# Expert loop of the MoE phase: earlier token gathers through a private copy of the row scale, and a new place for the hidden transposes

A Trainium2 kernel in raw Bass, reviewed for correctness before it was run.

## The reference

~~~python
import math
import jax, jax.numpy as jnp
from jax import lax
import numpy as np
D_MODEL = 1024
BATCH = 1
SEQ = 1024
DEPTH = 1
DEC_BATCH = 8
DEC_SEQ = 1
PAST_LEN = 1024
PAGE_SIZE = 128
MIX_WIDTH = D_MODEL
ATTN_WIDTH = MIX_WIDTH // 2
POOL_WIDTH = MIX_WIDTH - ATTN_WIDTH
HEAD_DIM = 64
N_HEADS = ATTN_WIDTH // HEAD_DIM
SB_SCALE = 1.0 / math.sqrt(HEAD_DIM)
SB_BIAS_INIT = -6.0
Q_BLOCK = 128
POOL_WINDOWS = (2, 4, 8, 16)
N_POOL_GROUPS = len(POOL_WINDOWS)
POOL_GROUP_WIDTH = POOL_WIDTH // N_POOL_GROUPS
POOL_STATE = max(POOL_WINDOWS) - 1
N_EXPERT_GROUPS = 4
EXPERTS_PER_GROUP = 8
N_EXPERTS = N_EXPERT_GROUPS * EXPERTS_PER_GROUP
TOP_K = 2
EXPERT_HIDDEN = D_MODEL // 2
MOE_BLOCK = 128
PLE_DIM = 256
RMS_EPS = 1e-6
kernel_name = 'hymba_stickbreak_pool_hmoe_step'
def rmsnorm(x, g):
    xf = x.astype(jnp.float32)
    xf = xf * lax.rsqrt(jnp.mean(xf * xf, axis=-1, keepdims=True) + RMS_EPS)
    return (xf * g.astype(jnp.float32)).astype(x.dtype)
def project(x, g_mix, w_in, g_q, g_k):
    b, t, _ = x.shape
    z = rmsnorm(x, g_mix) @ w_in
    q = z[..., :ATTN_WIDTH].reshape(b, t, N_HEADS, HEAD_DIM)
    k = z[..., ATTN_WIDTH:2 * ATTN_WIDTH].reshape(b, t, N_HEADS, HEAD_DIM)
    v = z[..., 2 * ATTN_WIDTH:3 * ATTN_WIDTH].reshape(b, t, N_HEADS, HEAD_DIM)
    u = z[..., 3 * ATTN_WIDTH:]
    return rmsnorm(q, g_q), rmsnorm(k, g_k), v, u
def stick_breaking(q, k, v, q_pos, k_pos, bias):
    z = jnp.einsum('bqhd,bkhd->bhqk', q.astype(jnp.float32), k.astype(jnp.float32)) * SB_SCALE
    z = z + bias.astype(jnp.float32)[None, :, None, None]
    mask = k_pos[None, :] < q_pos[:, None]
    log_beta = jax.nn.log_sigmoid(z)
    log_keep = jnp.where(mask, jax.nn.log_sigmoid(-z), 0.0)
    later = lax.cumsum(log_keep, axis=3, reverse=True) - log_keep
    a = jnp.where(mask, jnp.exp(log_beta + later), 0.0)
    return jnp.einsum('bhqk,bkhd->bqhd', a, v.astype(jnp.float32)).astype(v.dtype)
def stick_breaking_prompt(q, k, v, bias):
    b, s, h, d = q.shape
    n_blk = s // Q_BLOCK
    k_pos = jnp.arange(s)
    def one_block(i):
        qb = lax.dynamic_slice_in_dim(q, i * Q_BLOCK, Q_BLOCK, axis=1)
        q_pos = i * Q_BLOCK + jnp.arange(Q_BLOCK)
        return stick_breaking(qb, k, v, q_pos, k_pos, bias)
    out = lax.map(one_block, jnp.arange(n_blk))
    return out.transpose(1, 0, 2, 3, 4).reshape(b, s, h, d)
def pool_mix(u_ext, n_new, start_pos, w_pool, s_pool):
    b, length, c = u_ext.shape
    p0 = length - n_new
    uf = u_ext.astype(jnp.float32)
    cs = jnp.concatenate([jnp.zeros((b, 1, c), jnp.float32), jnp.cumsum(uf, axis=1)], axis=1)
    rows = np.arange(p0, length)
    pos = start_pos + np.arange(n_new)
    end = cs[:, rows + 1]
    u_new = uf[:, p0:]
    outs = []
    for gi, w in enumerate(POOL_WINDOWS):
        sl = slice(gi * POOL_GROUP_WIDTH, (gi + 1) * POOL_GROUP_WIDTH)
        beg = cs[:, np.maximum(rows + 1 - w, 0), sl]
        cnt = jnp.asarray(np.minimum(pos + 1, w), jnp.float32)[None, :, None]
        outs.append((end[..., sl] - beg) / cnt - u_new[..., sl])
    pooled = jnp.stack(outs, axis=2)
    y = jnp.einsum('btgc,gcd->btgd', pooled, w_pool.astype(jnp.float32)).reshape(b, n_new, c)
    return (y * s_pool.astype(jnp.float32)).astype(u_ext.dtype)
def hier_moe(x, w_rg, b_rg, w_re, b_re, w_gate, w_up, w_down):
    n = x.shape[0]
    p_grp = jax.nn.softmax((x @ w_rg).astype(jnp.float32) + b_rg.astype(jnp.float32), axis=-1)
    g_w, g_id = lax.top_k(p_grp, 1)
    le = ((x @ w_re).astype(jnp.float32) + b_re.astype(jnp.float32)).reshape(n, N_EXPERT_GROUPS, EXPERTS_PER_GROUP)
    le = jnp.take_along_axis(le, g_id[:, :, None], axis=1)[:, 0]
    e_w, e_id = lax.top_k(jax.nn.softmax(le, axis=-1), TOP_K)
    gates = g_w * e_w / jnp.sum(e_w, axis=-1, keepdims=True)
    expert = (g_id * EXPERTS_PER_GROUP + e_id).reshape(-1).astype(jnp.int32)
    n_assign = n * TOP_K
    tok = jnp.repeat(jnp.arange(n, dtype=jnp.int32), TOP_K)
    gate_flat = gates.reshape(-1)
    order = jnp.argsort(expert)
    e_s, tok_s, g_s = expert[order], tok[order], gate_flat[order]
    counts = jnp.bincount(expert, length=N_EXPERTS)
    starts = jnp.cumsum(counts) - counts
    pcounts = (counts + MOE_BLOCK - 1) // MOE_BLOCK * MOE_BLOCK
    pends = jnp.cumsum(pcounts)
    pstarts = pends - pcounts
    dest = pstarts[e_s] + jnp.arange(n_assign) - starts[e_s]
    n_blk = (n_assign + N_EXPERTS * (MOE_BLOCK - 1) + MOE_BLOCK - 1) // MOE_BLOCK
    n_slots = n_blk * MOE_BLOCK
    slot_tok = jnp.full((n_slots,), n, jnp.int32).at[dest].set(tok_s)
    slot_gate = jnp.zeros((n_slots,), jnp.float32).at[dest].set(g_s)
    blk_e = jnp.minimum(jnp.searchsorted(pends, jnp.arange(n_blk) * MOE_BLOCK, side='right'), N_EXPERTS - 1)
    x_pad = jnp.concatenate([x, jnp.zeros((1, x.shape[1]), x.dtype)], axis=0)
    def run_block(args):
        tok_b, e = args
        xb = x_pad[tok_b]
        hid = jax.nn.silu(xb @ w_gate[e]) * (xb @ w_up[e])
        return hid @ w_down[e]
    y_slots = lax.map(run_block, (slot_tok.reshape(n_blk, MOE_BLOCK), blk_e)).reshape(n_slots, -1)
    y = jnp.zeros((n + 1, x.shape[1]), jnp.float32).at[slot_tok].add(y_slots.astype(jnp.float32) * slot_gate[:, None])
    return y[:n].astype(x.dtype)
def finish(h, attn, pool, p, w_out, g_ffn, w_rg, b_rg, w_re, b_re, w_gate, w_up, w_down, g_ple, w_ple_gate, w_ple_proj):
    b, t, _ = h.shape
    mixed = jnp.concatenate([attn.reshape(b, t, ATTN_WIDTH), pool.astype(attn.dtype)], axis=-1)
    h = h + mixed @ w_out
    m = rmsnorm(h, g_ffn).reshape(b * t, D_MODEL)
    h = h + hier_moe(m, w_rg, b_rg, w_re, b_re, w_gate, w_up, w_down).reshape(b, t, D_MODEL)
    gate = jax.nn.sigmoid((rmsnorm(h, g_ple) @ w_ple_gate).astype(jnp.float32))
    h = h + (gate * (p @ w_ple_proj).astype(jnp.float32)).astype(h.dtype)
    return h
def setup_inputs(seed: int = 0) -> dict:
    key = jax.random.key(seed)
    ks = jax.random.split(key, 32)
    f32 = jnp.float32
    def nrm(k, shape, scale=1.0):
        return jax.random.normal(k, shape, f32) * scale
    n_pages = PAST_LEN // PAGE_SIZE
    n_used = DEC_BATCH * n_pages
    n_phys = n_used + max(1, n_used // 4)
    page_table = jax.random.permutation(ks[0], n_phys)[:n_used].reshape(DEC_BATCH, n_pages).astype(jnp.int32)
    n_in = 3 * ATTN_WIDTH + POOL_WIDTH
    return {
        'x_prompt': nrm(ks[1], (BATCH, SEQ, D_MODEL)),
        'x_sample': nrm(ks[2], (DEC_BATCH, DEC_SEQ, D_MODEL)),
        'cache_k': nrm(ks[3], (DEPTH, n_phys, PAGE_SIZE, N_HEADS, HEAD_DIM)),
        'cache_v': nrm(ks[4], (DEPTH, n_phys, PAGE_SIZE, N_HEADS, HEAD_DIM)),
        'state_pool': nrm(ks[5], (DEPTH, DEC_BATCH, POOL_STATE, POOL_WIDTH)),
        'page_table': page_table,
        'p_prompt': nrm(ks[6], (DEPTH, BATCH, SEQ, PLE_DIM)),
        'p_sample': nrm(ks[7], (DEPTH, DEC_BATCH, DEC_SEQ, PLE_DIM)),
        'g_mix': 1.0 + nrm(ks[8], (DEPTH, D_MODEL), 0.05),
        'w_in': nrm(ks[9], (DEPTH, D_MODEL, n_in), D_MODEL ** -0.5),
        'g_q': 1.0 + nrm(ks[10], (DEPTH, HEAD_DIM), 0.05),
        'g_k': 1.0 + nrm(ks[11], (DEPTH, HEAD_DIM), 0.05),
        'b_sb': SB_BIAS_INIT + nrm(ks[26], (DEPTH, N_HEADS), 0.5),
        'w_pool': nrm(ks[12], (DEPTH, N_POOL_GROUPS, POOL_GROUP_WIDTH, POOL_GROUP_WIDTH), POOL_GROUP_WIDTH ** -0.5),
        's_pool': 1.0 + nrm(ks[13], (DEPTH, POOL_WIDTH), 0.1),
        'w_out': nrm(ks[14], (DEPTH, MIX_WIDTH, D_MODEL), MIX_WIDTH ** -0.5),
        'g_ffn': 1.0 + nrm(ks[15], (DEPTH, D_MODEL), 0.05),
        'w_router_group': nrm(ks[16], (DEPTH, D_MODEL, N_EXPERT_GROUPS), D_MODEL ** -0.5),
        'b_router_group': nrm(ks[17], (DEPTH, N_EXPERT_GROUPS), 0.01),
        'w_router_expert': nrm(ks[18], (DEPTH, D_MODEL, N_EXPERTS), D_MODEL ** -0.5),
        'b_router_expert': nrm(ks[19], (DEPTH, N_EXPERTS), 0.01),
        'w_gate': nrm(ks[20], (DEPTH, N_EXPERTS, D_MODEL, EXPERT_HIDDEN), D_MODEL ** -0.5),
        'w_up': nrm(ks[21], (DEPTH, N_EXPERTS, D_MODEL, EXPERT_HIDDEN), D_MODEL ** -0.5),
        'w_down': nrm(ks[22], (DEPTH, N_EXPERTS, EXPERT_HIDDEN, D_MODEL), EXPERT_HIDDEN ** -0.5),
        'g_ple': 1.0 + nrm(ks[23], (DEPTH, D_MODEL), 0.05),
        'w_ple_gate': nrm(ks[24], (DEPTH, D_MODEL, D_MODEL), D_MODEL ** -0.5),
        'w_ple_proj': nrm(ks[25], (DEPTH, PLE_DIM, D_MODEL), PLE_DIM ** -0.5),
    }
def reference(x_prompt, x_sample, cache_k, cache_v, state_pool, page_table, p_prompt, p_sample,
              g_mix, w_in, g_q, g_k, b_sb, w_pool, s_pool, w_out, g_ffn,
              w_router_group, b_router_group, w_router_expert, b_router_expert,
              w_gate, w_up, w_down, g_ple, w_ple_gate, w_ple_proj):
    n_pages = page_table.shape[1]
    past_len = n_pages * PAGE_SIZE
    dec_b, dec_t, _ = x_sample.shape
    hp, hs = x_prompt, x_sample
    kp_list, vp_list, pp_list, ks_list, vs_list, ps_list = [], [], [], [], [], []
    for i in range(DEPTH):
        tail = (w_out[i], g_ffn[i], w_router_group[i], b_router_group[i], w_router_expert[i], b_router_expert[i],
                w_gate[i], w_up[i], w_down[i], g_ple[i], w_ple_gate[i], w_ple_proj[i])
        q, k, v, u = project(hp, g_mix[i], w_in[i], g_q[i], g_k[i])
        attn = stick_breaking_prompt(q, k, v, b_sb[i])
        pool = pool_mix(u, u.shape[1], 0, w_pool[i], s_pool[i])
        hp = finish(hp, attn, pool, p_prompt[i], *tail)
        kp_list.append(k)
        vp_list.append(v)
        pp_list.append(u[:, -POOL_STATE:])
        q, k, v, u = project(hs, g_mix[i], w_in[i], g_q[i], g_k[i])
        k_past = cache_k[i][page_table].reshape(dec_b, past_len, N_HEADS, HEAD_DIM).astype(k.dtype)
        v_past = cache_v[i][page_table].reshape(dec_b, past_len, N_HEADS, HEAD_DIM).astype(v.dtype)
        k_all = jnp.concatenate([k_past, k], axis=1)
        v_all = jnp.concatenate([v_past, v], axis=1)
        attn = stick_breaking(q, k_all, v_all, past_len + jnp.arange(dec_t), jnp.arange(past_len + dec_t), b_sb[i])
        ext = jnp.concatenate([state_pool[i].astype(u.dtype), u], axis=1)
        pool = pool_mix(ext, dec_t, past_len, w_pool[i], s_pool[i])
        hs = finish(hs, attn, pool, p_sample[i], *tail)
        ks_list.append(k)
        vs_list.append(v)
        ps_list.append(ext[:, -POOL_STATE:])
    k_prompt = jnp.stack(kp_list)
    v_prompt = jnp.stack(vp_list)
    pool_prompt = jnp.stack(pp_list)
    k_sample = jnp.stack(ks_list)
    v_sample = jnp.stack(vs_list)
    pool_sample = jnp.stack(ps_list)
    return (hp, hs, k_prompt, v_prompt, pool_prompt, k_sample, v_sample, pool_sample)
_drawn_inputs = setup_inputs
def setup_inputs(seed=0):
    import zlib
    import numpy as np
    out = dict(_drawn_inputs(seed))
    spreads = {}
    factors = {'g_q': 6.446,
     'b_sb': 3.229,
     'b_router_group': 13.363,
     'b_router_expert': 4.141,
     'g_ple': 7.183}
    for name, (base, spread) in spreads.items():
        noise = np.random.default_rng([zlib.crc32(name.encode()), seed]).standard_normal(out[name].shape)
        drawn = base * np.exp(spread * noise) if base else spread * noise
        out[name] = __import__('jax').numpy.asarray(drawn.astype(out[name].dtype))
    for name, factor in factors.items():
        out[name] = (out[name] * factor).astype(out[name].dtype)
    return out
~~~

## The kernel before

This version passed the check below.

Parts that the change does not touch are left out, as marked.

~~~python
import numpy as np
import concourse.bass as bass
from concourse import mybir
from contextlib import ExitStack
F32 = mybir.dt.float32
F32R = mybir.dt.float32r
BF16 = mybir.dt.bfloat16
I32 = mybir.dt.int32
ALU = mybir.AluOpType
ACT = mybir.ActivationFunctionType
AX = mybir.AxisListType
P = 128
D = 1024
KD = D // P
SEQ, NS = 1024, 8
T_ALL = 1 + SEQ // P
ROWS = T_ALL * P
AW = 512
H, HD = 8, 64
NG, PW = 4, 128
WINDOWS = (2, 4, 8, 16)
STATE = 15
PAGES = 8
E_ALL, EG, EPG = 32, 4, 8
F = 512
KF = F // P
NR = EG + E_ALL
PLE = 256
EPS = 1e-6
SCALE = HD ** -0.5
N_OVER = (2 * (SEQ + NS) - 1) // P
N_BLK = E_ALL + N_OVER
CHUNK = 512
W_RING = 4
MW = D + 16
NONE = 100000.0
V_PREV, V_FIRST, V_CUR, V_STATE, V_NEW = range(5)
# ... lines 38 to 57 left out
def build(nc, A, O):
    ctx = ExitStack()
    def dram(name, shape, dt=F32):
        return nc.dram_tensor(name, shape, dt, kind="Internal").ap()
    def sb(stack, name, shape, dt=F32):
        return stack.enter_context(nc.sbuf_tensor(name, shape, dt))
    def pb(stack, name, cols=CHUNK):
        return stack.enter_context(nc.psum_tensor(name, [P, cols], F32))
    def sem(name):
        return ctx.enter_context(nc.semaphore(name))
# ... lines 68 to 70 left out
    with ctx:
# ... lines 72 to 97 left out
        PASSES = [(rnd, T) for rnd in range(2) for T in range(T_ALL)]
        NP = len(PASSES)
# ... lines 100 to 161 left out
        N_CONST = 5
        BURSTS = [(jj, bq) for jj in range(PAGES // 2) for bq in range(2)]
        QUADS = [(j, bq) for j in range(PAGES) for bq in range(2)]
        BURST_PASS = 2
        QUAD_PASS, QUADS_A_PASS = 11, 3
        def quads_of(i):
            return range(max(0, (i - QUAD_PASS) * QUADS_A_PASS), max(0, min(len(QUADS), (i - QUAD_PASS + 1) * QUADS_A_PASS)))
        with nc.Block() as block:
            @block.sync
            def _(sp):
                def load_xt(i):
                    T = PASSES[i][1]
# ... lines 174 to 195 left out
                def load_quad(n):
# ... lines 197 to 201 left out
                    for g in range(4):
                        page = page_of("cache_v", 4 * bq + g, j)
                        slot = w_raw[(n % 2) * 2 + g // 2][:, (g % 2) * AW:(g % 2 + 1) * AW]
                        sp.dma_start(slot, A["cache_v"][bass.ds(page, 1), :, :].rearrange("a p n -> (a p) n")).then_inc(s_vp[n % 2], 16)
                load_xt(0)
                sp.dma_start(cols[:], A["c_cols"]).then_inc(s_first, 16)
# ... lines 208 to 379 left out
            def _(act):
                def split_x_hi(i):
                    act.wait_ge(s_xt, 16 * (i + 1))
                    if i >= 2:
                        act.wait_ge(z_done, i - 1)
                    act.activation(x_hi[i % 2][:].rearrange("p k n -> p (k n)"), xt_raw[:], ACT.Copy).then_inc(xhi_ready, 1)
                def split_w_hi(rnd, k):
                    raw = w_first[k] if rnd == 0 else w_raw[k % W_RING][:]
                    act.wait_ge(s_wr[k], 16 * (rnd + 1))
                    if rnd == 1:
                        act.wait_ge(w_used, k + 1)
                    act.activation(w_hi[:, k, :], raw, ACT.Copy, scale=g_mix_c[:, k:k + 1]).then_inc(whi_ready, 1)
                def stats(T):
                    act.wait_ge(s_x, 16 * (T + 1))
# ... lines 394 to 398 left out
                def copy_z(T):
                    act.wait_ge(rx_ready, T + 1)
                    act.wait_ge(z_done, T + 1)
                    if T >= 2:
                        act.wait_ge(qkn_ready, T - 1)
                    act.activation(sq[T % 2], p_z[T % 2][:], ACT.Square, scale=rs1[:, T:T + 1]).then_inc(sq_ready, 1)
                    act.activation(z_qk[T % 2], p_z[T % 2][:], ACT.Copy, scale=rs1[:, T:T + 1]).then_inc(zqk_ready, 1)
                    act.wait_ge(var16, T + 1)
                    act.activation(st16[:, 1, :], st16[:, 0, :], ACT.Sqrt).then_inc(std16, 1)
                def copy_qkT(T):
                    act.wait_ge(qkt_done, T)
                    for half, out in enumerate((qT, kT)):
                        act.activation(out[:, :, (T - 1) * P:T * P], p_a[:, half * AW:(half + 1) * AW].rearrange("p (c n) -> p c n", n=P),
                                       ACT.Copy).then_inc(qkT_ready, 1)
                def copy_pooled(T):
                    act.wait_ge(pool_done, T + 1)
                    if T > 0:
                        act.wait_ge(py_done, T)
                    act.activation(pooledT[:].rearrange("p g n -> p (g n)"), p_pool, ACT.Copy).then_inc(pooledT_ready, 1)
                def copy_mixed(T):
                    act.wait_ge(py_done, T + 1)
# ... lines 420 to 429 left out
                for i, (rnd, T) in enumerate(PASSES):
# ... lines 431 to 441 left out
                    if i == T_ALL + 1:
                        act.wait_ge(scored, len(BURSTS))
                        act.activation(keep_d, p_b[:], ACT.Sigmoid, bias=nbs_c, scale=-SCALE).then_inc(d_step, 1)
                        act.activation(beta_d, p_b[:], ACT.Sigmoid, bias=pbs_c, scale=SCALE).then_inc(d_step, 1)
                    if i > T_ALL:
                        copy_pooled(i - T_ALL - 1)
                        if i == T_ALL + 1:
                            act.wait_ge(d_step, 4)
                            act.activation(wk[:].rearrange("p j n -> p (j n)"), p_b[:], ACT.Copy).then_inc(wk_ready, 1)
                            act.wait_ge(qkn_ready, T_ALL)
                        copy_mixed(i - T_ALL - 1)
# ... lines 453 to 576 left out
        GRP = 4
# ... lines 578 to 639 left out
        with nc.Block() as block:
# ... lines 641 to 647 left out
            def _(pool):
                for j in range(2):
                    pool.dma_start(x_r[j][:], A["x_all"][bass.ts(jobs[j], P), :]).then_inc(s_xr[j], 16)
                for what, arg in plan:
                    if what == "rows":
                        j = arg
                        T = jobs[j]
# ... lines 655 to 663 left out
            def _(pe):
                for what, arg in plan:
# ... lines 666 to 702 left out
                    elif what == "piece":
                        j, k = arg
                        T = jobs[j]
# ... lines 706 to 738 left out
            def _(act):
                for what, arg in plan:
# ... lines 741 to 754 left out
                    elif what == "turn":
# ... lines 756 to 759 left out
                        act.activation(aT[arg % 2][:].rearrange("p a b n -> p a (b n)")[:, :, 0:w],
                                       p_at[:].rearrange("p (a n) -> p a n", a=2)[:, :, 0:w], ACT.Copy).then_inc(at_copied, 1)
                    elif what == "attn":
                        act.wait_ge(o_done, max(n for n in range(len(units)) if units[n][0] == arg) + 1)
                        if arg >= 3:
                            act.wait_ge(w_done, fills[jobs.index(arg - 2), "h1"] + 1)
                        act.activation(mixT[arg % 2][:].rearrange("p c n -> p (c n)"), p_o[:], ACT.Copy).then_inc(attn_copied, 1)
                    elif what == "rows":
                        j, T = arg, jobs[arg]
                        act.wait_ge(at_done, turns_to[what, arg] + 1)
                        if j >= 1:
                            act.wait_ge(w_done, fills[j - 1, "logits"] + 1)
                        act.activation(hT[:].rearrange("p c n -> p (c n)"), p_at[:], ACT.Copy).then_inc(at_copied, 1)
                        if j >= 1:
                            act.wait_ge(h_ss, j)
                        act.activation(x_r[j % 2][:], h_sb[j % 2][:], ACT.Square, accum_out=h_sq[:, T:T + 1]).then_inc(h_ss, 1)
            @block.vector
            def _(dve):
# ... lines 778 to 781 left out
                for what, arg in plan:
# ... lines 783 to 797 left out
                    elif what == "piece":
                        j, k = arg
                        T = jobs[j]
# ... lines 801 to 826 left out
        over = sb(moe, "overflow_blocks", [P, 1 + N_OVER], I32)
        x_g = [sb(moe, f"x_gathered{i}", [P, MW]) for i in range(2)]
        s_wg = [sem("w_gate_loaded0"), sem("w_gate_loaded1")]
        s_wu = [sem("w_up_loaded0"), sem("w_up_loaded1")]
# ... lines 831 to 861 left out
        R = [sb(p3, f"row_onehot{i}", [P, P]) for i in range(4)]
        B = [sb(p3, f"block_onehot{i}", [P, 2, N_BLK]) for i in range(4)]
# ... lines 864 to 869 left out
        with nc.Block() as block:
            @block.sync
            def _(sp):
                sp.dma_start(c3[:], A["c_route"]).then_inc(s_c3, 16)
                sp.dma_start(tri_f[:], A["c_tri"]).then_inc(s_c3, 16)
                for e in range(2):
# ... lines 876 to 878 left out
                    if e == 0:
                        sp.wait_ge(rs_ready, 2)
                        with nc.allow_non_contiguous_dma(reason="the last 16 columns of each row"):
                            sp.dma_start(m_dram.rearrange("(t p) n -> p t n", p=P)[:, :, D:MW], h_rs_rows[:]).then_inc(s_rs, 16)
                sp.wait_ge(s_c3, 32)
                sp.wait_ge(s_rs, 16)
            @block.gpsimd
            def _(pool):
                pool.memset(x_g[0][:], 0.0).then_inc(xg_zero, 1)
                pool.memset(x_g[1][:], 0.0).then_inc(xg_zero, 1)
                pool.wait_ge(s_c3, 32)
                pool.wait_ge(slots_ready, 1)
# ... lines 891 to 921 left out
            def _(dve):
# ... lines 923 to 927 left out
                V = dve
# ... lines 929 to 932 left out
                def ts(out, a, s1, s2, o1, o2=None):
                    if o2 is None:
                        chain(V.tensor_scalar(out, a, s1, None, o1))
                    else:
# ... lines 937 to 1011 left out
                        V.tensor_scalar(B[n % 4][:, 0, :], iota_b, col, y_val[:, c, t:t + 1], ALU.is_equal, ALU.mult).then_inc(oh_ready, 1)
                        V.tensor_scalar(B[n % 4][:, 1, :], iota_b, col, m_val[:, t:t + 1], ALU.is_equal, ALU.mult).then_inc(oh_ready, 1)
                V.wait_ge(exp_out, 2)
                red(s9[:, 10, :], r4[1][:], ALU.add)
                ts(s9[:, 11, :], s9[:, 5, :], 1.0, None, ALU.add)
                tt(s9[:, 10, :], s9[:, 10, :], s9[:, 11, :], ALU.mult)
                chain(V.reciprocal(gate_w[:, 0, :], s9[:, 10, :]))
                tt(gate_w[:, 1, :], gate_w[:, 0, :], s9[:, 5, :], ALU.mult)
                V.wait_ge(oh_used, 2 * T9)
                chain(V.tensor_copy(tab[:, 0, :, :].rearrange("p a b -> p (a b)"), p_tab[:, 0:2 * N_BLK]))
                ts(tab[:, 1, :, :], tab[:, 0, :, :], 0.0, NONE, ALU.is_equal, ALU.mult)
                tt(tab[:, 1, :, :], tab[:, 1, :, :], tab[:, 0, :, :], ALU.add)
                ts(tab[:, 1, :, :], tab[:, 1, :, :], -1.0, None, ALU.add)
                chain(V.tensor_copy(y_idx[:], tab[:, 1, 0, :]))
                chain(V.tensor_copy(m_idx[:], tab[:, 1, 1, :]))
        p3.close()
        s_ple = sem("ple_weights_loaded")
        p4 = ExitStack()
        NCH, RING, KC = 6, 4, 4
        idx_m = [sb(p4, f"idx_m{i}", [P, 1], I32) for i in range(2)]
        idx_y = [sb(p4, f"idx_y{i}", [P, 1], I32) for i in range(2)]
        w_hi = [sb(p4, f"w_hi{i}", [P, KC, CHUNK], F32R) for i in range(RING)]
        w_lo = [sb(p4, f"w_lo{i}", [P, KC, CHUNK], F32R) for i in range(RING)]
        x_hi = [sb(p4, f"xeT_hi{i}", [P, KD, P], F32R) for i in range(2)]
        x_lo = [sb(p4, f"xeT_lo{i}", [P, KD, P], F32R) for i in range(2)]
        act_g = sb(p4, "silu_gate", [P, F])
        hid = sb(p4, "hidden", [P, F])
        h_hi = sb(p4, "hiddenT_hi", [P, KF, P], F32R)
        h_lo = sb(p4, "hiddenT_lo", [P, KF, P], F32R)
        y_sb = [sb(p4, f"y{i}", [P, D]) for i in range(2)]
        p_xe = pb(p4, "p_xe", 2 * CHUNK)
        p_g, p_u, p_ht = pb(p4, "p_g"), pb(p4, "p_u"), pb(p4, "p_ht")
        p_y = pb(p4, "p_y", 2 * CHUNK)
        s_xg = [sem("x_gathered0"), sem("x_gathered1")]
        s_ys = [sem("y_scattered0"), sem("y_scattered1")]
        idx_ready, pool_held = sem("indices_copied"), sem("pool_waits_held")
        xe_t, xhi_ready, xlo_ready = sem("xe_transposed"), sem("xeT_hi_ready"), sem("xeT_lo_ready")
        hi_ready, lo_ready, chunk_used = sem("w_hi_ready"), sem("w_lo_ready"), sem("w_chunk_used")
        silu_ready, hid_ready = sem("silu_ready"), sem("hidden_ready")
        ht_done, hhi_ready, hlo_ready = sem("hidden_transposed"), sem("hiddenT_hi_ready"), sem("hiddenT_lo_ready")
        y_a = sem("y_copied")
        GATE, UP, DOWN = (0, 1), (2, 3), (4, 5)
        def chunk_of(c, par):
            if c in GATE:
                return w_g[par][:, KC * c:KC * c + KC, :]
            if c in UP:
                return w_u[par][:, KC * (c - 2):KC * (c - 2) + KC, :]
            return w_d[par][:, c - 4, :, :]
        def loaded_sem(c, par):
            return (s_wg if c in GATE else s_wu if c in UP else s_wd)[par]
        def split_hi(act, c, par, slot, loaded, place):
            act.wait_ge(loaded_sem(c, par), loaded)
            act.wait_ge(chunk_used, place + 1)
            act.activation(w_hi[slot][:], chunk_of(c, par), ACT.Copy).then_inc(hi_ready, 1)
        def split_lo(dve, c, par, slot, place):
            dve.wait_ge(hi_ready, place + 1)
            dve.tensor_tensor(out=w_lo[slot][:], in0=chunk_of(c, par), in1=w_hi[slot][:], op=ALU.subtract).then_inc(lo_ready, 1)
        def multiply(pe, c, par, slot, place, hi_ready=hi_ready, lo_ready=lo_ready, chunk_used=chunk_used):
            if c in DOWN:
                out, a_hi, a_lo, k0 = p_y[:, (c - 4) * CHUNK:(c - 3) * CHUNK], h_hi, h_lo, 0
                first, last = True, True
            else:
                out, a_hi, a_lo, k0 = (p_g if c in GATE else p_u)[:], x_hi[par], x_lo[par], KC * (c % 2)
                first, last = c % 2 == 0, c % 2 == 1
            pe.wait_ge(hi_ready, place + 1)
            for k in range(KC):
                pe.matmul(out, a_hi[:, k0 + k, :], w_hi[slot][:, k, :], start=(first and k == 0), stop=False)
                pe.matmul(out, a_lo[:, k0 + k, :], w_hi[slot][:, k, :], start=False, stop=False)
            pe.wait_ge(lo_ready, place + 1)
            for k in range(KC):
                ins = pe.matmul(out, a_hi[:, k0 + k, :], w_lo[slot][:, k, :], start=False, stop=(last and k == KC - 1))
            ins.then_inc(chunk_used, 1)
        def experts(eng, body):
            for e in range(3):
                body(e, e % 2, None)
            with eng.Fori(0, (E_ALL - 6) // 2) as i:
                body(i * 2 + 3, 1, i)
                body(i * 2 + 4, 0, i)
            for e in range(E_ALL - 3, E_ALL):
                body(e, e % 2, None)
        def turn(e, par, i):
            return e // 2 + 1 if i is None else (i + 2 if par else i + 3)
        def next_turn(e, i):
            return (e + 1) // 2 + 1 if i is None else i + 3
        def place_of(e, j):
            if isinstance(e, int) and e == E_ALL - 1:
                j -= 2
            return e * NCH + 4 + j
        def slot_of(par, j, last=False):
            return (2 * par + j - (2 if last else 0)) % RING
        def is_last(e, i):
            return i is None and e == E_ALL - 1
        with nc.Block() as block:
            @block.sync
            def _(sp):
                def expert(e, par, i):
                    if i is None and e + 2 >= E_ALL:
                        return
                    sl = slice(e + 2, e + 3) if i is None else bass.ds(e + 2, 1)
                    sp.wait_ge(lo_ready, 2 if i is None and e == 0 else e * NCH)
                    load_part(sp, sl, 0, w_g[par], s_wg[par])
                    sp.wait_ge(lo_ready, e * NCH + 4)
                    load_part(sp, sl, 1, w_u[par], s_wu[par])
                    sp.wait_ge(lo_ready, e * NCH + 8)
                    load_part(sp, sl, 2, w_d[par], s_wd[par])
                experts(sp, expert)
                last = E_ALL - 2
                sp.wait_ge(lo_ready, last * NCH + 4)
                sp.dma_start(w_g[0][:].rearrange("p k n -> p (k n)"), A["w_ple_gate"][:, 0, :]).then_inc(s_ple, 16)
                sp.dma_start(w_u[0][:].rearrange("p k n -> p (k n)"), A["w_ple_gate"][:, 1, :]).then_inc(s_ple, 16)
                sp.wait_ge(lo_ready, last * NCH + 8)
                sp.dma_start(w_d[0][:, 0, :, :].rearrange("p k n -> p (k n)"), A["w_ple_proj"]).then_inc(s_ple, 16)
            @block.gpsimd
            def _(pool):
                def gather(e, par, nth_index):
                    pool.tensor_copy(idx_m[par][:], m_idx[:, bass.ds(e, 1)]).then_inc(idx_ready, 1)
                    pool.wait_ge(idx_ready, nth_index)
                    pool.sem_inc(pool_held, 1)
                    pool.indirect_dma_start(out=x_g[par][:], out_offset=None, in_=m_dram,
                                            in_offset=bass.IndirectOffsetOnAxis(ap=idx_m[par][:, 0:1], axis=0),
                                            bounds_check=ROWS - 1, oob_is_err=False).then_inc(s_xg[par], 16)
                pool.wait_ge(xg_zero, 2)
                gather(0, 0, 1)
                gather(1, 1, 2)
                def expert(e, par, i):
                    if i is not None or e + 2 < E_ALL:
                        pool.wait_ge(hid_ready, e + 1)
                        pool.sem_inc(pool_held, 1)
                        gather(e + 2, par, e * 2 + 3)
                    pool.wait_ge(y_a, e + 1)
                    pool.sem_inc(pool_held, 1)
                    pool.tensor_copy(idx_y[par][:], y_idx[:, bass.ds(e, 1)]).then_inc(idx_ready, 1)
                    pool.wait_ge(idx_ready, e * 2 + 4 if i is not None or e < E_ALL - 2 else E_ALL + e + 1)
                    pool.sem_inc(pool_held, 1)
                    pool.indirect_dma_start(out=y_dram, out_offset=bass.IndirectOffsetOnAxis(ap=idx_y[par][:, 0:1], axis=0),
                                            in_=y_sb[par][:], in_offset=None,
                                            bounds_check=2 * ROWS - 1, oob_is_err=False).then_inc(s_ys[par], 16)
                experts(pool, expert)
                pool.wait_ge(s_ys[0], 16 * (E_ALL // 2))
                pool.wait_ge(s_ys[1], 16 * (E_ALL // 2))
            @block.tensor
            def _(pe):
                pe.sem_inc(chunk_used, RING)
                def transpose_x(par, nth):
                    pe.wait_ge(s_xg[par], nth * 16)
                    for k in range(KD):
                        ins = pe.transpose(p_xe[:, k * P:(k + 1) * P], x_g[par][:, k * P:(k + 1) * P], ident[:])
                    ins.then_inc(xe_t, 1)
                transpose_x(0, 1)
                pe.wait_ge(xlo_ready, 1)
                for j, c in enumerate(GATE):
                    multiply(pe, c, 0, j, j)
                transpose_x(1, 1)
                for j, c in enumerate(UP):
                    multiply(pe, c, 0, 2 + j, 2 + j)
                def transpose_hidden(e):
                    pe.wait_ge(hid_ready, e + 1)
                    for c in range(KF):
                        ins = pe.transpose(p_ht[:, c * P:(c + 1) * P], hid[:, c * P:(c + 1) * P], ident[:])
                    ins.then_inc(ht_done, 1)
                def expert(e, par, i):
                    last = is_last(e, i)
                    if not last:
                        pe.wait_ge(xlo_ready, e + 2)
                        pe.wait_ge(silu_ready, e + 1)
                        multiply(pe, GATE[0], 1 - par, slot_of(par, 0), place_of(e, 0))
                    transpose_hidden(e)
                    if not last:
                        multiply(pe, GATE[1], 1 - par, slot_of(par, 1), place_of(e, 1))
                    pe.wait_ge(hlo_ready, e + 1)
                    if not (i is None and e == 0):
                        pe.wait_ge(y_a, e)
                    for j, c in enumerate(DOWN):
                        multiply(pe, c, par, slot_of(par, 2 + j, last), place_of(e, 2 + j))
                    if i is not None or e + 2 < E_ALL:
                        transpose_x(par, turn(e, par, i) + 1)
                    if not last:
                        for j, c in enumerate(UP):
                            multiply(pe, c, 1 - par, slot_of(par, 4 + j), place_of(e, 4 + j))
                experts(pe, expert)
            @block.scalar
            def _(act):
                def copy_x(e, par):
                    act.wait_ge(xe_t, e + 1)
                    act.activation(x_hi[par][:].rearrange("p k n -> p (k n)"), p_xe[:], ACT.Copy).then_inc(xhi_ready, 1)
                def copy_y(e, par, i):
                    act.wait_ge(chunk_used, place_of(e, 3) + 1 + RING)
                    if not (i is None and e < 2):
                        act.wait_ge(s_ys[par], (turn(e, par, i) - 1) * 16)
                    act.activation(y_sb[par][:], p_y[:], ACT.Copy).then_inc(y_a, 1)
                def silu(e, par):
                    if not (isinstance(e, int) and e == 0):
                        act.wait_ge(hid_ready, e)
                    act.activation(act_g[:], p_g[:], ACT.Silu, scale=x_g[par][:, D:D + 1]).then_inc(silu_ready, 1)
                for j in range(2):
                    split_hi(act, j, 0, j, 16, j)
                copy_x(0, 0)
                for j in range(2, 4):
                    split_hi(act, j, 0, j, 16, j)
                copy_x(1, 1)
                act.wait_ge(chunk_used, 2 + RING)
                silu(0, 0)
                def expert(e, par, i):
                    last = is_last(e, i)
                    mine, following = turn(e, par, i) * 16, next_turn(e, i) * 16
                    def split(c, j):
                        down = c in DOWN
                        split_hi(act, c, par if down else 1 - par, slot_of(par, j, last), mine if down else following, place_of(e, j))
                    if not last:
                        split(GATE[0], 0)
                    if not (i is None and e == 0):
                        copy_y(e - 1, 1 - par, None if i is None else (i - 1 if par else i))
                    if not last:
                        split(GATE[1], 1)
                    split(DOWN[0], 2)
                    act.wait_ge(ht_done, e + 1)
                    act.activation(h_hi[:].rearrange("p k n -> p (k n)"), p_ht[:], ACT.Copy).then_inc(hhi_ready, 1)
                    split(DOWN[1], 3)
                    if last:
                        copy_y(e, par, None)
                        return
                    split(UP[0], 4)
                    act.wait_ge(chunk_used, place_of(e, 1) + 1 + RING)
                    silu(e + 1, 1 - par)
                    split(UP[1], 5)
                    if i is not None or e + 2 < E_ALL:
                        copy_x(e + 2, par)
                experts(act, expert)
            @block.vector
            def _(dve):
                def copy_x(e, par):
                    dve.wait_ge(xhi_ready, e + 1)
                    dve.tensor_tensor(out=x_lo[par][:].rearrange("p k n -> p (k n)"), in0=p_xe[:], in1=x_hi[par][:].rearrange("p k n -> p (k n)"),
                                      op=ALU.subtract).then_inc(xlo_ready, 1)
                for j in range(2):
                    split_lo(dve, j, 0, j, j)
                copy_x(0, 0)
                for j in range(2, 4):
                    split_lo(dve, j, 0, j, j)
                copy_x(1, 1)
                def expert(e, par, i):
                    last = is_last(e, i)
                    def split(c, j):
                        split_lo(dve, c, par if c in DOWN else 1 - par, slot_of(par, j, last), place_of(e, j))
                    if not last:
                        split(GATE[0], 0)
                        split(GATE[1], 1)
                    dve.wait_ge(silu_ready, e + 1)
                    dve.wait_ge(chunk_used, e * NCH + 4 + RING)
                    if not (i is None and e == 0):
                        dve.wait_ge(ht_done, e)
                    dve.scalar_tensor_tensor(out=hid[:], in0=p_u[:], scalar=x_g[par][:, D:D + 1], in1=act_g[:],
                                             op0=ALU.mult, op1=ALU.mult).then_inc(hid_ready, 1)
                    split(DOWN[0], 2)
                    dve.wait_ge(hhi_ready, e + 1)
                    dve.tensor_tensor(out=h_lo[:].rearrange("p k n -> p (k n)"), in0=p_ht[:], in1=h_hi[:].rearrange("p k n -> p (k n)"),
                                      op=ALU.subtract).then_inc(hlo_ready, 1)
                    split(DOWN[1], 3)
                    if last:
                        return
                    split(UP[0], 4)
                    split(UP[1], 5)
                    if i is not None or e + 2 < E_ALL:
                        copy_x(e + 2, par)
                experts(dve, expert)
        v_w, v_x, v_y = sem("over_weights"), sem("over_gathered"), sem("over_scattered")
        v_i, v_free, v_xt, v_xh, v_xl = (sem("over_indices"), sem("over_turn_free"), sem("over_x_T"), sem("over_xT_hi"),
                                         sem("over_xT_lo"))
        v_wh, v_wl, v_used = sem("over_w_hi"), sem("over_w_lo"), sem("over_chunk_used")
        v_s, v_h, v_ht, v_hh, v_hl, v_yc = (sem("over_silu"), sem("over_hidden"), sem("over_hidden_T"),
                                            sem("over_hiddenT_hi"), sem("over_hiddenT_lo"), sem("over_y_copied"))
        def over_multiply(pe, c, place):
            multiply(pe, c, 0, c % RING, place, v_wh, v_wl, v_used)
        with nc.Block() as block:
            def turns(eng, body, extra=None):
# ... lines 1287 to 1302 left out
            def _(pool):
                pool.sem_inc(v_free, 1)
                pool.sem_inc(v_used, RING)
                def body(v):
                    pool.tensor_copy(idx_m[0][:], m_idx[:, bass.ds(v + E_ALL, 1)]).then_inc(v_i, 1)
                    pool.tensor_copy(idx_y[0][:], y_idx[:, bass.ds(v + E_ALL, 1)]).then_inc(v_i, 1)
                    pool.wait_ge(v_i, v * 2 + 2)
                    pool.sem_inc(pool_held, 1)
                    pool.indirect_dma_start(out=x_g[0][:], out_offset=None, in_=m_dram,
                                            in_offset=bass.IndirectOffsetOnAxis(ap=idx_m[0][:, 0:1], axis=0),
                                            bounds_check=ROWS - 1, oob_is_err=False).then_inc(v_x, 16)
                    pool.wait_ge(v_yc, v + 1)
                    pool.sem_inc(pool_held, 1)
                    pool.indirect_dma_start(out=y_dram, out_offset=bass.IndirectOffsetOnAxis(ap=idx_y[0][:, 0:1], axis=0),
                                            in_=y_sb[0][:], in_offset=None,
                                            bounds_check=2 * ROWS - 1, oob_is_err=False).then_inc(v_y, 16)
                    pool.wait_ge(v_y, v * 16 + 16)
                    pool.sem_inc(v_free, 1)
                turns(pool, body)
            @block.tensor
            def _(pe):
                def body(v):
                    pe.wait_ge(v_x, v * 16 + 16)
                    for k in range(KD):
                        ins = pe.transpose(p_xe[:, k * P:(k + 1) * P], x_g[0][:, k * P:(k + 1) * P], ident[:])
                    ins.then_inc(v_xt, 1)
                    pe.wait_ge(v_xl, v + 1)
                    for c in GATE + UP:
                        over_multiply(pe, c, v * NCH + c)
                    pe.wait_ge(v_h, v + 1)
                    for c in range(KF):
                        ins = pe.transpose(p_ht[:, c * P:(c + 1) * P], hid[:, c * P:(c + 1) * P], ident[:])
                    ins.then_inc(v_ht, 1)
                    pe.wait_ge(v_hl, v + 1)
# ... lines 1337 to 1340 left out
            def _(act):
                def body(v):
                    act.wait_ge(v_xt, v + 1)
                    act.activation(x_hi[0][:].rearrange("p k n -> p (k n)"), p_xe[:], ACT.Copy).then_inc(v_xh, 1)
                    act.wait_ge(v_w, v * 48 + 48)
                    for c in GATE + UP:
                        act.wait_ge(v_used, v * NCH + c + 1)
                        act.activation(w_hi[c % RING][:], chunk_of(c, 1), ACT.Copy).then_inc(v_wh, 1)
                    act.wait_ge(v_used, v * NCH + 2 + RING)
                    act.activation(act_g[:], p_g[:], ACT.Silu, scale=x_g[0][:, D:D + 1]).then_inc(v_s, 1)
                    for c in DOWN:
                        act.wait_ge(v_used, v * NCH + c + 1)
                        act.activation(w_hi[c % RING][:], chunk_of(c, 1), ACT.Copy).then_inc(v_wh, 1)
                    act.wait_ge(v_ht, v + 1)
                    act.activation(h_hi[:].rearrange("p k n -> p (k n)"), p_ht[:], ACT.Copy).then_inc(v_hh, 1)
                turns(act, body)
            @block.vector
            def _(dve):
                def body(v):
# ... lines 1360 to 1366 left out
                    dve.wait_ge(v_used, v * NCH + 4 + RING)
                    dve.scalar_tensor_tensor(out=hid[:], in0=p_u[:], scalar=x_g[0][:, D:D + 1], in1=act_g[:],
                                             op0=ALU.mult, op1=ALU.mult).then_inc(v_h, 1)
                    dve.wait_ge(v_hh, v + 1)
# ... lines 1371 to 1374 left out
                turns(dve, body)
        p4.close()
        moe.close()
        p5 = ExitStack()
# ... lines 1379 to 1402 left out
        KB = KD + PLE // P
# ... lines 1404 to 1408 left out
        def loads(T, i, par):
            return T // 2 + 1 if i is None else (i + 1 if par else i + 2)
        with nc.Block() as block:
            @block.sync
            def _(sp):
# ... lines 1414 to 1423 left out
                def tile(T, par, i=None):
                    if i is not None or T + 2 < T_ALL:
                        sp.wait_ge(nt_done, T + 1)
                        load(T + 2, par)
# ... lines 1428 to 1433 left out
            def _(pe):
# ... lines 1435 to 1442 left out
                def tile(T, par, i=None):
                    first = isinstance(T, int) and T == 0
                    pe.wait_ge(plhi_ready, T + 1)
                    pe.wait_ge(pllo_ready, T + 1)
                    pe.wait_ge(nhi_ready, T + 1)
                    pe.wait_ge(nlo_ready, T + 1)
                    for n in range(2):
                        cs = slice(n * CHUNK, (n + 1) * CHUNK)
                        if not first:
                            pe.wait_ge(gp_ready, T * 2 - 1 + n)
                        for k in range(KB):
# ... lines 1454 to 1462 left out
                        ins.then_inc(gt_done, 1)
                        if n == 0 and (i is not None or T + 1 < T_ALL):
                            transposes(T + 1, 1 - par)
                tiles(pe, tile)
            @block.scalar
            def _(act):
                act.wait_ge(s_ple, 48)
                def split_hi(n, ks):
                    for k in ks:
                        raw, w_h, _, g = weight(n, k)
                        act.activation(w_h, raw, ACT.Copy, scale=1.0 if g is None else g).then_inc(whi_ready, 1)
                def stats(T, par):
                    act.wait_ge(h2_ready, T + 1)
                    if not (isinstance(T, int) and T == 0):
                        act.wait_ge(ss5, T)
                    act.activation(junk5[:], h2[par][:], ACT.Square, accum_out=st5[par][:, 0:1]).then_inc(ss5, 1)
                    act.wait_ge(nt_done, T + 1)
                    act.activation(n_hi[par][:].rearrange("p k n -> p (k n)"), p_nt[:], ACT.Copy).then_inc(nhi_ready, 1)
                    act.activation(pl_hi[par][:].rearrange("p k n -> p (k n)"), p_plt[:, 0:PLE], ACT.Copy).then_inc(plhi_ready, 1)
                    act.wait_ge(var5, T + 1)
                    act.activation(st5[par][:, 2:3], st5[par][:, 1:2], ACT.Sqrt).then_inc(std5, 1)
# ... lines 1484 to 1487 left out
                def tile(T, par, i=None):
# ... lines 1489 to 1491 left out
                    for n in range(2):
                        cs = slice(n * CHUNK, (n + 1) * CHUNK)
                        act.wait_ge(gt_done, T * 2 + n + 1)
                        if not (isinstance(T, int) and T == 0):
                            act.wait_ge(gp_ready, T * 2 - 1 + n)
                        act.activation(sg[:, cs], p_gt[:, cs], ACT.Sigmoid, scale=st5[par][:, 3:4]).then_inc(sg_ready, 1)
                tiles(act, tile)
            @block.vector
# ... lines 1500 to 1588 left out
def kernel(**inputs):
# ... lines 1590 to 1603 left out
    cols[:, 45] = np.tile(bias, P // H)
# ... lines 1605 to 1632 left out
    A = {k[3:]: nc.dram_tensor(k, v.shape, mybir.dt.from_np(v.dtype), kind="ExternalInput").ap() for k, v in arrays.items()}
    outs = {"y_all": (ROWS, D), "k_all": (ROWS, AW), "v_all": (ROWS, AW),
            "pool_prompt": (STATE, AW), "pool_sample": (NS, STATE, AW)}
    O = {k: nc.dram_tensor("out_" + k, s, F32, kind="ExternalOutput").ap() for k, s in outs.items()}
# ... lines 1637 to 1643 left out
~~~

## The change

The gather for a later expert had to wait until the DVE had finished with the row scale in column `D` of `x_g`. The scale is now copied by ACT into `x_sc` right after the PE transposes, so `x_g[par]` is free much earlier and the gather for expert `e + 4` can be issued during expert `e`. The transposes of the hidden tile are also moved behind the first pair of matmuls of the second gate chunk, so that the PE has work while `hid` is being finished.

~~~diff
--- before.py
+++ after.py
@@ -1029,8 +1029,9 @@
         p4 = ExitStack()
         NCH, RING, KC = 6, 4, 4
         idx_m = [sb(p4, f"idx_m{i}", [P, 1], I32) for i in range(2)]
         idx_y = [sb(p4, f"idx_y{i}", [P, 1], I32) for i in range(2)]
+        x_sc = [sb(p4, f"x_scale{i}", [P, 1]) for i in range(2)]
         w_hi = [sb(p4, f"w_hi{i}", [P, KC, CHUNK], F32R) for i in range(RING)]
         w_lo = [sb(p4, f"w_lo{i}", [P, KC, CHUNK], F32R) for i in range(RING)]
         x_hi = [sb(p4, f"xeT_hi{i}", [P, KD, P], F32R) for i in range(2)]
         x_lo = [sb(p4, f"xeT_lo{i}", [P, KD, P], F32R) for i in range(2)]
@@ -1044,8 +1045,9 @@
         p_y = pb(p4, "p_y", 2 * CHUNK)
         s_xg = [sem("x_gathered0"), sem("x_gathered1")]
         s_ys = [sem("y_scattered0"), sem("y_scattered1")]
         idx_ready, pool_held = sem("indices_copied"), sem("pool_waits_held")
+        xsc_ready = sem("x_scale_copied")
         xe_t, xhi_ready, xlo_ready = sem("xe_transposed"), sem("xeT_hi_ready"), sem("xeT_lo_ready")
         hi_ready, lo_ready, chunk_used = sem("w_hi_ready"), sem("w_lo_ready"), sem("w_chunk_used")
         silu_ready, hid_ready = sem("silu_ready"), sem("hidden_ready")
         ht_done, hhi_ready, hlo_ready = sem("hidden_transposed"), sem("hiddenT_hi_ready"), sem("hiddenT_lo_ready")
@@ -1065,9 +1067,9 @@
             act.activation(w_hi[slot][:], chunk_of(c, par), ACT.Copy).then_inc(hi_ready, 1)
         def split_lo(dve, c, par, slot, place):
             dve.wait_ge(hi_ready, place + 1)
             dve.tensor_tensor(out=w_lo[slot][:], in0=chunk_of(c, par), in1=w_hi[slot][:], op=ALU.subtract).then_inc(lo_ready, 1)
-        def multiply(pe, c, par, slot, place, hi_ready=hi_ready, lo_ready=lo_ready, chunk_used=chunk_used):
+        def multiply(pe, c, par, slot, place, hi_ready=hi_ready, lo_ready=lo_ready, chunk_used=chunk_used, behind_first=None):
             if c in DOWN:
                 out, a_hi, a_lo, k0 = p_y[:, (c - 4) * CHUNK:(c - 3) * CHUNK], h_hi, h_lo, 0
                 first, last = True, True
             else:
@@ -1076,8 +1078,10 @@
             pe.wait_ge(hi_ready, place + 1)
             for k in range(KC):
                 pe.matmul(out, a_hi[:, k0 + k, :], w_hi[slot][:, k, :], start=(first and k == 0), stop=False)
                 pe.matmul(out, a_lo[:, k0 + k, :], w_hi[slot][:, k, :], start=False, stop=False)
+                if k == 0 and behind_first:
+                    behind_first()
             pe.wait_ge(lo_ready, place + 1)
             for k in range(KC):
                 ins = pe.matmul(out, a_hi[:, k0 + k, :], w_lo[slot][:, k, :], start=False, stop=(last and k == KC - 1))
             ins.then_inc(chunk_used, 1)
@@ -1132,17 +1136,21 @@
                                             bounds_check=ROWS - 1, oob_is_err=False).then_inc(s_xg[par], 16)
                 pool.wait_ge(xg_zero, 2)
                 gather(0, 0, 1)
                 gather(1, 1, 2)
+                for e in range(2):
+                    pool.wait_ge(xsc_ready, e + 1)
+                    pool.sem_inc(pool_held, 1)
+                    gather(e + 2, e, e + 3)
                 def expert(e, par, i):
-                    if i is not None or e + 2 < E_ALL:
-                        pool.wait_ge(hid_ready, e + 1)
+                    if i is not None or e + 4 < E_ALL:
+                        pool.wait_ge(xsc_ready, e + 3)
                         pool.sem_inc(pool_held, 1)
-                        gather(e + 2, par, e * 2 + 3)
+                        gather(e + 4, par, e * 2 + 5)
                     pool.wait_ge(y_a, e + 1)
                     pool.sem_inc(pool_held, 1)
                     pool.tensor_copy(idx_y[par][:], y_idx[:, bass.ds(e, 1)]).then_inc(idx_ready, 1)
-                    pool.wait_ge(idx_ready, e * 2 + 4 if i is not None or e < E_ALL - 2 else E_ALL + e + 1)
+                    pool.wait_ge(idx_ready, e * 2 + 6 if i is not None or e < E_ALL - 4 else E_ALL + e + 1)
                     pool.sem_inc(pool_held, 1)
                     pool.indirect_dma_start(out=y_dram, out_offset=bass.IndirectOffsetOnAxis(ap=idx_y[par][:, 0:1], axis=0),
                                             in_=y_sb[par][:], in_offset=None,
                                             bounds_check=2 * ROWS - 1, oob_is_err=False).then_inc(s_ys[par], 16)
@@ -1174,11 +1182,12 @@
                     if not last:
                         pe.wait_ge(xlo_ready, e + 2)
                         pe.wait_ge(silu_ready, e + 1)
                         multiply(pe, GATE[0], 1 - par, slot_of(par, 0), place_of(e, 0))
-                    transpose_hidden(e)
-                    if not last:
-                        multiply(pe, GATE[1], 1 - par, slot_of(par, 1), place_of(e, 1))
+                    if last:
+                        transpose_hidden(e)
+                    else:
+                        multiply(pe, GATE[1], 1 - par, slot_of(par, 1), place_of(e, 1), behind_first=lambda: transpose_hidden(e))
                     pe.wait_ge(hlo_ready, e + 1)
                     if not (i is None and e == 0):
                         pe.wait_ge(y_a, e)
                     for j, c in enumerate(DOWN):
@@ -1192,18 +1201,24 @@
             @block.scalar
             def _(act):
                 def copy_x(e, par):
                     act.wait_ge(xe_t, e + 1)
+                    if not (isinstance(e, int) and e < 2):
+                        act.wait_ge(hid_ready, e - 1)
+                    act.activation(x_sc[par][:], x_g[par][:, D:D + 1], ACT.Copy).then_inc(xsc_ready, 1)
                     act.activation(x_hi[par][:].rearrange("p k n -> p (k n)"), p_xe[:], ACT.Copy).then_inc(xhi_ready, 1)
                 def copy_y(e, par, i):
                     act.wait_ge(chunk_used, place_of(e, 3) + 1 + RING)
                     if not (i is None and e < 2):
                         act.wait_ge(s_ys[par], (turn(e, par, i) - 1) * 16)
                     act.activation(y_sb[par][:], p_y[:], ACT.Copy).then_inc(y_a, 1)
                 def silu(e, par):
-                    if not (isinstance(e, int) and e == 0):
+                    if isinstance(e, int) and e == 0:
+                        act.wait_ge(xsc_ready, 1)
+                    else:
+                        act.wait_ge(xsc_ready, e + 1)
                         act.wait_ge(hid_ready, e)
-                    act.activation(act_g[:], p_g[:], ACT.Silu, scale=x_g[par][:, D:D + 1]).then_inc(silu_ready, 1)
+                    act.activation(act_g[:], p_g[:], ACT.Silu, scale=x_sc[par][:]).then_inc(silu_ready, 1)
                 for j in range(2):
                     split_hi(act, j, 0, j, 16, j)
                 copy_x(0, 0)
                 for j in range(2, 4):
@@ -1259,9 +1274,10 @@
                     dve.wait_ge(silu_ready, e + 1)
                     dve.wait_ge(chunk_used, e * NCH + 4 + RING)
                     if not (i is None and e == 0):
                         dve.wait_ge(ht_done, e)
-                    dve.scalar_tensor_tensor(out=hid[:], in0=p_u[:], scalar=x_g[par][:, D:D + 1], in1=act_g[:],
+                    dve.wait_ge(xsc_ready, e + 1)
+                    dve.scalar_tensor_tensor(out=hid[:], in0=p_u[:], scalar=x_sc[par][:], in1=act_g[:],
                                              op0=ALU.mult, op1=ALU.mult).then_inc(hid_ready, 1)
                     split(DOWN[0], 2)
                     dve.wait_ge(hhi_ready, e + 1)
                     dve.tensor_tensor(out=h_lo[:].rearrange("p k n -> p (k n)"), in0=p_ht[:], in1=h_hi[:].rearrange("p k n -> p (k n)"),
~~~

## The check

The check is the build for the chip, then a run in the instruction-level simulator with its race detector on. The run must end, and the outputs must be finite and agree with the reference within bounds. The ways it can end:

A. it passes
B. a data race: two accesses to the same memory (SBUF, PSUM or DRAM) that nothing orders, a PSUM bank conflict among them
C. a semaphore race: a wait that different increments can meet, or an increment or clear that is not ordered with a wait and can change what the wait sees
D. deadlock or hang: instructions wait on each other for ever, whether the build finds the cycle, the simulator stops, or the run times out
E. NaN or inf turns up in an output or on the way
F. wrong values: finite, but they differ from the reference by more than the check allows
G. a read of memory that was never written or still holds another tile's data, or an access out of bounds
H. the build refuses the kernel: no space, an operand or instruction that the hardware rules do not allow, or a check of the builder such as low-precision accumulation
I. the chip stops the program with an error

## The review, before the run

**x_g, PE and ACT readers.** `gather(e + 4, par, ...)` overwrites the buffer of expert e+2. Pool waits `xsc_ready >= e + 3`, which is signalled in `copy_x(e + 2)` after `act.wait_ge(xe_t, e + 1)` (with its own e). That covers both the transposes and the scale read. SiLU and the DVE product no longer read `x_g` here. Safe.

**s_xg.** The next gather of a parity is issued only after PE has waited for the previous one, through `xe_t` and `xsc_ready`. Two gathers never share the count in flight. Safe.

**x_sc.** The rewrite for expert e waits `hid_ready >= e - 1`, so `hid(e-2)` is done, and that product itself waited for `silu_ready`. Readers wait `xsc_ready >= e + 1`. Safe.

**PE order.** `transpose_hidden(e)` now sits inside the GATE[1] group, but it writes `p_ht`, not `p_g`. `hid(e)` needs the GATE[1] splits but not its multiply. The hi split of GATE[1] needs only the chunks up to DOWN of e-1. ACT waits for `ht_done` after both gate splits and the first down split. No cycle. The `p_ht` reuse is covered by `hlo_ready` in the previous expert.

**Pool progress.** Gather e+2 is issued in Pool's expert e-2, before `copy_x(e + 2)` needs it. `y_a >= e + 1` comes from ACT's expert e+1, which needs no later Pool work. No deadlock found.

**idx_ready and trip bounds.** `experts` runs e = 0..2 unrolled, then `eng.Fori(0, (E_ALL - 6) // 2)` with 13 trips covering e = 3..28, then e = 29..31 unrolled. The guard is `if i is not None or e + 4 < E_ALL`. Inside the loop it is always true, so e = 28 issues `gather(32, 0, 61)`. The old lookahead of two made the loop's last gather 30, which was legal. A lookahead of four overruns the loop by one expert.

Column 32 of `m_idx` exists, because it is the first overflow block, so this is no out-of-bounds access. It does add one increment that the tail formula does not count:
- The prologue gives 4 increments, and e = 0..28 give 2 each, so the count is 62. The wait at e = 28 is 28·2+6 = 62, which is right.
- At e = 29, `tensor_copy(idx_y[1])` produces increment 63, but the wait is `E_ALL + e + 1` = 62, already met by e = 28.
- At e = 30, increment 64 is waited for as 63. At e = 31, increment 65 is waited for as 64.

In all three tail experts the wait no longer covers the copy it was written for. The indirect scatter reads `idx_y[par]` as its offsets with nothing ordering that read after the Pool write. Pool program order is not enough: the Trainium skill's GPSIMD Engine Reference says consecutive Pool instructions are no barrier between the Q7 cores, and a wait on the producer's semaphore is needed. Every other index copy here has that wait. All increments come from Pool in order, so this is a data race rather than an ambiguous semaphore.

**The stray gather.** No `wait_ge` names the seventeenth count on `s_xg[0]`.

**Other.** `x_sc` adds 4 bytes of data per partition and buffer, so space is a small worry. `x_sc`, `x_g`, `act_g` and `hid` are fp32. Padding rows hold zeros or older finite rows, as before. If a simulator executes the Pool copy before the scatter, values would still come out right, so the race detector is the likely catcher.

The place that deserves the least trust is the gather guard, together with the `E_ALL - 4` boundary of the `idx_ready` wait at e = 28 and 29.

A 10%, B 78%, C 5%, D 2%, E 0%, F 2%, G 1%, H 2%, I 0%.

Forecast: B.

## The result

The version failed with a data race.

~~~text
RaceCondition: Single-core race (core 0)
READ(idx_y1) without proper synchronization with prior op WRITE(idx_y1) which is Pool instruction #179, but this READ is only synchronized with Pool instructions through #177.
Prior Instruction I-7057 :  PL TensorCopy out=[dt.int32@idx_y1_set:[[1, 128], [1, 1]]] in=[dt.int32@y_row_of_slot_set+29:[[48, 128], [1, 1]]]  update:S[indices_copied]++1
Current Instruction I-7062 :  PL DMACopy out=[dt.float32@expert_rows_set:[[1024, 2304], [1, 1024]]] in=[dt.float32@y1_set:[[1024, 128], [1, 1024]], dt.int32@idx_y1_set:[[1, 128], [1, 1]], R[Pool_val_2303_7060]] queue=qPoolDynamic mode=Copy oob_is_err=False cce_op=AluOpType.bypass single_packet=False ant_dge_precooked=False  update:S[y_scattered1]+=16
~~~

## The repair

A later version passed the same check. Against the failing version:

~~~diff
--- before.py
+++ after.py
@@ -1082,22 +1082,22 @@
                 if k == 0 and behind_first:
                     behind_first()
             pe.wait_ge(lo_ready, place + 1)
             for k in range(KC):
                 ins = pe.matmul(out, a_hi[:, k0 + k, :], w_lo[slot][:, k, :], start=False, stop=(last and k == KC - 1))
             ins.then_inc(chunk_used, 1)
         def experts(eng, body):
             for e in range(3):
                 body(e, e % 2, None)
-            with eng.Fori(0, (E_ALL - 6) // 2) as i:
+            with eng.Fori(0, (E_ALL - 8) // 2) as i:
                 body(i * 2 + 3, 1, i)
                 body(i * 2 + 4, 0, i)
-            for e in range(E_ALL - 3, E_ALL):
+            for e in range(E_ALL - 5, E_ALL):
                 body(e, e % 2, None)
         def turn(e, par, i):
             return e // 2 + 1 if i is None else (i + 2 if par else i + 3)
         def next_turn(e, i):
             return (e + 1) // 2 + 1 if i is None else i + 3
         def place_of(e, j):
             if isinstance(e, int) and e == E_ALL - 1:
                 j -= 2
             return e * NCH + 4 + j
~~~

## Why

**The fault.** The change raises the gather lookahead from two experts to four and leaves the trip bounds of `experts` as they were. That helper runs e = 0..2 unrolled. Then `eng.Fori(0, (E_ALL - 6) // 2)` makes 13 trips for e = 3..28, and e = 29..31 follow unrolled.

The guard `if i is not None or e + 4 < E_ALL:` is always true inside the loop. At e = 28 it therefore issues `gather(e + 4, ...)` for an expert 32, which is not one of the 32 experts. With the old lookahead the last gather in the loop was for expert 30.

**The arithmetic.** Each gather and each copy into `idx_y` raises `idx_ready` by one.
- The four gathers of the prologue bring it to 4.
- Experts 0 to 28 add two each, so it stands at 62 after e = 28. The wait there is 28·2 + 6 = 62, which still fits, because it counts the extra gather too.
- At e = 29 there is no gather. The copy into `idx_y[1]` is increment 63, but the wait is `E_ALL + e + 1` = 62. The copy of e = 28 has already met it.
- At e = 30 and e = 31 the copies are increments 64 and 65, and the waits are 63 and 64. They are short by one in the same way.

The tail formula assumes 32 gathers in all, and there are 33.

**The message.** The prior instruction reads `y_row_of_slot_set+29` and writes `idx_y1_set`. That is `pool.tensor_copy(idx_y[par][:], y_idx[:, bass.ds(e, 1)])` at e = 29. The current instruction is the scatter that takes `idx_y1_set` as its row offsets. It is synchronised with Pool only through #177, and the write is #179. A wait that is one increment short fits this. How the tool numbers Pool instructions is not shown, so #177 is not tied here to a particular line.

**The repair.** `eng.Fori(0, (E_ALL - 8) // 2)` makes 12 trips, e = 3..26, and the last gather in the loop is for expert 30. `range(E_ALL - 5, E_ALL)` runs e = 27..31 with `i` equal to `None`, so the second half of the guard decides. At e = 27 it gathers expert 31, and at e = 28 nothing. After e = 27 the count is 4 + 56 = 60. The copies of e = 28..31 are increments 61 to 64, and `E_ALL + e + 1` gives 61 to 64.

Both lines are needed. With the first alone, experts 27 and 28 would be skipped. With the second alone, they would run twice. One trip covers an odd and an even expert, so 27 and 28 leave the loop together. The other formulas hold for the peeled experts: `turn` and `next_turn` give the same numbers for `i` equal to `None` as in the loop.

This is a cure and not a silencing, since the superfluous gather is gone and each scatter waits for its own copy. Adding one to the tail wait would also cover the three copies, but it would keep the gather for expert 32 (not run).

`x_sc`, `xsc_ready` and the transposes moved through `behind_first` have nothing to do with the message. They stand unchanged in the version that passed.

**Not settled.** In the lines shown, no `wait_ge` names the seventeenth count on `s_xg[0]`. Whether it could meet the overflow turns' use of `idx_m[0]` and `x_g[0]` is not shown. The run stopped at e = 29, so no run shows whether that would have been reported.

## On a chip

The Trainium skill's GPSIMD Engine Reference says that consecutive Pool instructions do not hold the Q7 cores together, and that a read of partitions written by another core can return stale bytes without a wait on the producer's semaphore; stale bytes in `idx_y[1]` at e = 29 would be the rows of expert 27, so rows would be scattered to wrong places. Whether this scatter would lose that race on a chip is not shown.

## The review in hindsight

The review was right in both cause and letter. The deciding step was to write out the trip range of `experts` (e = 3..28 in the loop) and hold the new guard against its last trip: "so e = 28 issues `gather(32, 0, 61)`".

It then carried the surplus increment through the tail as numbers, 63 against 62, 64 against 63 and 65 against 64. It also saw why e = 28 itself stays clean, since its wait of 62 counts the extra gather. That places the first failing access at e = 29 on `idx_y[1]`, which is the tensor and the column the tool names.

The choice between B and C also rested on a checked reason: all increments of `idx_ready` come from Pool in order, so the short wait leaves a read uncovered and makes no count ambiguous.

The seventeenth gather on `s_xg[0]`, which it names, agrees with the code shown.

## What to carry to other kernels

When a change lengthens a prefetch distance, recompute the last index that the rolled loop can prefetch. A guard of the form `i is not None or e + n < LIMIT` checks nothing inside the loop, so the loop bounds have to keep the last e plus n below the limit. Then count the semaphore through the last rolled trip and the first peeled one: here one surplus increment left the trip that made it consistent and made each of the three tail waits on `idx_ready` one short. On Pool such a short wait matters even within one queue, because the Trainium skill's GPSIMD Engine Reference does not accept program order in place of the wait where a Pool instruction reads partitions that another Q7 core wrote.
